# A change to a kernel

A Trainium2 kernel in Tile for eight cores. Each change is traced through the code before it is run; then its result is given, and at the end why.

## The inputs

From the reference program:

~~~python
D_MODEL = 1024
BATCH = 1
SEQ = 512
DEPTH = 2
N_A = DEPTH // 2
N_B = DEPTH - N_A
PLE_DIM = 256
SSM_WIDTH = D_MODEL
SSM_GROUP = 16
SSM_GROUPS = SSM_WIDTH // SSM_GROUP
SSM_STATE = 64
SSM_CHUNK = 128
DT_MIN = 0.001
DT_MAX = 0.1
HEAD_DIM = 64
V_DIM = 2 * HEAD_DIM
N_HEADS = D_MODEL // V_DIM
ATTN_WIDTH = N_HEADS * V_DIM
Q_BLOCK = 128
REL_BUCKETS = 32
REL_MAX_EXACT = REL_BUCKETS // 2
REL_MAX_DIST = 128
EPS = 1e-6
NEG_INF = -1e30
kernel_name = "yoco_s5_diffattn_hybrid"
_drawn_inputs = setup_float32
def setup_float32(seed: int = 0) -> dict:
    key = jax.random.key(0)
    ks = iter(jax.random.split(key, 40))
    def nrm(shape, std):
        return jax.random.normal(next(ks), shape, jnp.float32) * std
    def gain(shape):
        return 1.0 + nrm(shape, 0.02)
    E, G, P, C = SSM_WIDTH, SSM_GROUPS, SSM_STATE, SSM_GROUP
    inp = {}
    inp['x'] = nrm((BATCH, SEQ, D_MODEL), 1.0)
    inp['p'] = nrm((DEPTH, BATCH, SEQ, PLE_DIM), 1.0)
    inp['a_norm_g'] = gain((N_A, D_MODEL))
    inp['a_w_in'] = nrm((N_A, D_MODEL, 2 * E), D_MODEL ** -0.5)
    inp['a_lam_re'] = -0.5 + nrm((N_A, G, P), 0.01)
    inp['a_lam_im'] = jnp.float32(math.pi) * jnp.arange(P, dtype=jnp.float32) + nrm((N_A, G, P), 0.01)
    inp['a_log_dt'] = jax.random.uniform(next(ks), (N_A, G), jnp.float32, math.log(DT_MIN), math.log(DT_MAX))
    inp['a_b_re'] = nrm((N_A, G, P, C), (2 * C) ** -0.5)
    inp['a_b_im'] = nrm((N_A, G, P, C), (2 * C) ** -0.5)
    inp['a_c_re'] = nrm((N_A, G, C, P), 0.5)
    inp['a_c_im'] = nrm((N_A, G, C, P), 0.5)
    inp['a_d'] = nrm((N_A, E), 1.0)
    inp['a_w_glu'] = nrm((N_A, E, 2 * E), E ** -0.5)
    inp['a_w_out'] = nrm((N_A, E, D_MODEL), E ** -0.5)
    inp['kv_norm_g'] = gain((D_MODEL,))
    inp['w_k'] = nrm((D_MODEL, N_HEADS * 2 * HEAD_DIM), D_MODEL ** -0.5)
    inp['w_v'] = nrm((D_MODEL, N_HEADS * V_DIM), D_MODEL ** -0.5)
    inp['k_norm_g'] = gain((HEAD_DIM,))
    inp['b_norm_g'] = gain((N_B, D_MODEL))
    inp['b_w_in'] = nrm((N_B, D_MODEL, N_HEADS * 2 * HEAD_DIM + ATTN_WIDTH), D_MODEL ** -0.5)
    inp['b_q_norm_g'] = gain((N_B, HEAD_DIM))
    inp['b_lam_q1'] = nrm((N_B, HEAD_DIM), 0.1)
    inp['b_lam_k1'] = nrm((N_B, HEAD_DIM), 0.1)
    inp['b_lam_q2'] = nrm((N_B, HEAD_DIM), 0.1)
    inp['b_lam_k2'] = nrm((N_B, HEAD_DIM), 0.1)
    inp['b_subln_g'] = gain((N_B, V_DIM))
    inp['b_w_out'] = nrm((N_B, ATTN_WIDTH, D_MODEL), ATTN_WIDTH ** -0.5)
    inp['rel_bias'] = nrm((REL_BUCKETS, N_HEADS), 0.5)
    inp['ple_w_proj'] = nrm((DEPTH, PLE_DIM, D_MODEL), 0.5 * PLE_DIM ** -0.5)
    inp['ple_w_gate'] = nrm((DEPTH, D_MODEL, D_MODEL), D_MODEL ** -0.5)
    return inp
def setup_float32(seed=0):
    import zlib
    import numpy as np
    out = dict(_drawn_inputs(seed))
    spreads = {}
    factors = {'a_norm_g': 7.872,
     'a_lam_re': 8.0,
     'kv_norm_g': 5.733,
     'k_norm_g': 8.0,
     'b_norm_g': 5.893,
     'b_q_norm_g': 8.0,
     'b_lam_q1': 5.462,
     'b_lam_k1': 8.0,
     'b_subln_g': 8.0}
    for name, (base, spread) in spreads.items():
        noise = np.random.default_rng([zlib.crc32(name.encode()), seed]).standard_normal(out[name].shape)
        drawn = base * np.exp(spread * noise) if base else spread * noise
        out[name] = __import__('jax').numpy.asarray(drawn.astype(out[name].dtype))
    for name, factor in factors.items():
        out[name] = (out[name] * factor).astype(out[name].dtype)
    return out
def setup_inputs():
    return {k: jnp.asarray(v).astype(jnp.bfloat16) for k, v in setup_float32(0).items()}
~~~

## The kernel

This version passes the check below.

~~~python
import math
import ml_dtypes
import numpy as np
import concourse.bass as bass
import concourse.tile as tile
from concourse import mybir
F32 = mybir.dt.float32
F16 = mybir.dt.float16
BF = mybir.dt.bfloat16
A = mybir.AluOpType
AF = mybir.ActivationFunctionType
AX = mybir.AxisListType
GROUPS = [list(range(8))]
EPS = 1e-6
LAM_INIT = 0.8 - 0.6 * math.exp(-0.3)
TWO_PI = 6.283185
def input_shard_spec():
    s = ("core_a", "core_b", "hbm")
    return {
        "x": (None, s, None),
        "p": (None, None, s, None),
        "a_lam_re": (None, s, None),
        "a_lam_im": (None, s, None),
        "a_log_dt": (None, s),
        "a_b_re": (None, s, None, None),
        "a_b_im": (None, s, None, None),
        "a_c_re": (None, s, None, None),
        "a_c_im": (None, s, None, None),
        "a_d": (None, s),
        "w_k": (None, s),
        "w_v": (None, s),
        "rel_bias": (None, s),
    }
def _bucket(rel):
    n = max(rel, 0)
    if n < 16:
        return n
    nf = np.float32(n)
    v = np.log(nf / np.float32(16)) / np.float32(math.log(128 / 16)) * np.float32(16)
    return min(16 + int(np.float32(v)), 31)
def _consts():
    c = np.zeros((128, 73), np.float32)
    c[:, 0:9] = np.arange(9)[None]
    c[:, 9:73] = np.arange(1, 65)[None]
    oh = np.zeros((33, 640), np.float32)
    for x in range(640):
        rel = 511 - x
        if rel >= 0:
            oh[_bucket(rel), x] = 1
        else:
            oh[32, x] = 1
    sel = np.zeros((2, 8, 4, 128), np.float32)
    for t in range(4):
        for c_ in range(2):
            sel[:, 2 * t + c_, t, 64 * c_ : 64 * c_ + 64] = 1
    return c, oh, sel.reshape(16, 512)
def kernel(tc, ins, outs):
    nc = tc.nc
    out = outs[0]
    V, S, G, PE, SP = nc.vector, nc.scalar, nc.gpsimd, nc.tensor, nc.sync
    cst_np, oh_np, sel_np = _consts()
    cst_d = nc.inline_tensor(cst_np, name="cst")
    oh_d = nc.inline_tensor(oh_np.astype(ml_dtypes.bfloat16), name="onehot")
    sel_d = nc.inline_tensor(sel_np.astype(ml_dtypes.bfloat16), name="sel")
    id_d = nc.inline_tensor(np.eye(128).astype(ml_dtypes.bfloat16), name="ident")
    from contextlib import ExitStack
    with ExitStack() as es:
        sb = es.enter_context(tc.sbuf_pool(name="sb", bufs=1))
        rot = es.enter_context(tc.sbuf_pool(name="rot", bufs=2))
        ps = es.enter_context(tc.psum_pool(name="ps", bufs=4))
        psS = es.enter_context(tc.psum_pool(name="psS", bufs=1))
        dr = es.enter_context(tc.tile_pool(name="dr", bufs=1, space=bass.MemoryType.DRAM))
        es.enter_context(nc.allow_non_contiguous_dma(reason="small parameter layouts"))
        es.enter_context(nc.allow_low_precision(reason="fp16 activations"))
        def bank(name, shape=None, dt=F32):
            return ps.tile(shape or [128, 512], dt, name=name, tag="b")
        ET = mybir.EngineType
        es.enter_context(
            tc.manual_schedule(engines={ET.Activation, ET.SP, ET.PE, ET.DVE, ET.Pool})
        )
        I32 = mybir.dt.int32
        AG = dict(repeat="R p f -> S p R f")
        A2A = dict(rearrange="R p S f -> S p R f")
        def open_(dsts, stream):
            cm = tc.collective(replica_groups=GROUPS, shared_outs=dsts, sems=len(dsts), stream=stream)
            return cm, cm.__enter__(), dsts
        def send_(opened, srcs, between=None, **kw):
            cm, cc, dsts = opened
            incs = []
            for d, s_, rs in zip(dsts, srcs, cc.sems):
                if incs and between:
                    between()
                incs.append(cc.remote_dma_broadcast_einops(d, s_, remote_sem=rs, **kw))
            for d, rs, inc in zip(dsts, cc.sems, incs):
                cc.wait_inc(rs, inc, acquire=[d])
            cm.__exit__(None, None, None)
        xt0 = sb.tile([128, 2, 8, 4, 64], F16, name="xt0")
        yallt = sb.tile([128, 2, 8, 256], F16, name="yallt")
        yall = [yallt[:, h] for h in range(2)]
        y2a = sb.tile([128, 8, 64], F16, name="y2a")
        xallt = sb.tile([128, 2, 8, 4, 64], F16, name="xallt")
        xall = [xallt[:, h] for h in range(2)]
        stall = sb.tile([128, 8, 2, 64], F16, name="stall")
        o2a = sb.tile([128, 8, 64], F16, name="o2a")
        V1 = sb.tile([16, 128], BF, name="V1")
        ldt = sb.tile([4, 2], BF, name="ldt")
        cst = sb.tile([128, 73], F32, name="cst")
        bt = sb.tile([128, 2, 4, 16], BF, name="bt")
        ct_n = sb.tile([128, 2, 64], BF, name="ct_n")
        xo = sb.tile([64, 1024], BF, name="xo")
        idb = sb.tile([128, 128], BF, name="idb")
        SP.dma_start(out=xo[:], in_=ins["x"][0])
        S.dma_start(out=idb[:], in_=id_d[:, :])
        SP.dma_start(out=V1[0:4, :], in_=ins["a_lam_re"][0].rearrange("(q g) p -> q (g p)", g=2))
        SP.dma_start(out=V1[4:8, :], in_=ins["a_lam_im"][0].rearrange("(q g) p -> q (g p)", g=2))
        S.dma_start(out=V1[8:16, :], in_=ins["a_norm_g"][0].rearrange("(k p) -> k p", p=128))
        G.dma_start(out=ldt[:], in_=ins["a_log_dt"][0, :].rearrange("(q g) -> q g", g=2))
        G.dma_start(out=cst[:], in_=cst_d[:, :])
        c0 = open_([xt0[:, h].rearrange("p r k t -> p r (k t)") for h in range(2)], "c0")
        pid = SP.partition_id()
        wuz = sb.tile([128, 8, 2, 128], BF, name="wuz", tag="wa")
        win = ins["a_w_in"][0].rearrange("(k p) n -> p k n", p=128)
        for h in range(2):
            SP.dma_start(out=wuz[:, :, h], in_=win[:, :, bass.ds(pid * 128 + 1024 * h, 128)])
        for r, nm in enumerate(("a_c_re", "a_c_im")):
            SP.dma_start(out=ct_n[:, r], in_=ins[nm][0].rearrange("g c p -> (g c) p"))
        for r, nm in enumerate(("a_b_re", "a_b_im")):
            SP.dma_start(out=bt[:, r], in_=ins[nm][0].rearrange("(q g) p c -> (g p) q c", g=2))
        wproj = sb.tile([128, 2, 2, 1024], BF, name="wproj")
        V2 = sb.tile([20, 128], BF, name="V2")
        rb = sb.tile([33, 1], BF, name="rb")
        lv = sb.tile([1, 4, 64], BF, name="lv")
        V.memset(rb[:], -1e30)
        two = lambda ap: ap.unsqueeze(1).to_broadcast([1, 2, 64])
        SP.dma_start(out=V2[0:8, :], in_=ins["kv_norm_g"].rearrange("(k p) -> k p", p=128))
        SP.dma_start(out=V2[8:16, :], in_=ins["b_norm_g"][0].rearrange("(k p) -> k p", p=128))
        SP.dma_start(out=V2[16:17, :], in_=ins["b_subln_g"][0:1, :])
        SP.dma_start(out=V2[17:18, :].rearrange("o (h d) -> o h d", h=2), in_=two(ins["b_q_norm_g"][0:1, :]))
        SP.dma_start(out=V2[18:19, :].rearrange("o (h d) -> o h d", h=2), in_=two(ins["k_norm_g"][:].unsqueeze(0)))
        SP.dma_start(out=V2[19:20, :], in_=ins["a_d"][0:1, :])
        SP.dma_start(out=rb[0:32, :], in_=ins["rel_bias"][:, :])
        dum = sb.tile([128, 1], F32, name="dum")
        V.memset(dum[:], 1.0)
        dum2 = sb.tile([128, 1], F32, name="dum2")
        def preload(f):
            S.activation(dum2[:], dum[:], f)
        preload(AF.Exp)
        W = sb.tile([128, 2, 9, 2, 16, 4], F16, name="W")
        KB = sb.tile([128, 8, 128], F16, name="KB")
        XW = sb.tile([128, 2, 8, 4, 2, 16], F16, name="XW")
        id16 = sb.tile([128, 128], F16, name="id16")
        ones = sb.tile([128, 128], BF, name="ones")
        bones = sb.tile([128, 128], BF, name="bones")
        k64 = sb.tile([1, 128], BF, name="k64")
        G.memset(W[:], 0.0)
        G.memset(KB[:], 0.0)
        V.memset(XW[:], 0.0)
        wm = sb.tile([128, 512], BF, name="wm")
        V.memset(wm[:], 0.0)
        V.memset(ones[:], 1.0)
        V.memset(k64[:], 64.0)
        mgc = sb.tile([128, 2], F32, name="mgc")
        V.memset(mgc[:, 0:1], 0.25 * TWO_PI)
        V.memset(bones[:], 0.0)
        V.memset(bones[0:64, 0:64], 1.0)
        V.memset(bones[64:128, 64:128], 1.0)
        S4 = [psS.tile([128, 512], F32, name=f"S4{i}", tag=f"S4{i}") for i in range(4)]
        wbank = [S4[0][:]]
        def warm(n):
            for _ in range(n):
                PE.matmul(wbank[0], lhsT=ones[:], rhs=wm[:], start=True, stop=True)
        ncst = cst[:, 0:9]
        mcst = cst[:, 9:73]
        ssx = sb.tile([64, 1], F32, name="ssx")
        rsx = sb.tile([64, 1], F32, name="rsx")
        junk = rot.tile([128, 1024], BF, name="junk", tag="big")
        xn = sb.tile([64, 1024], F16, name="xn")
        ldw = sb.tile([4, 2, 64], BF, name="ldw")
        V.tensor_copy(ldw[:], ldt[:].unsqueeze(2).to_broadcast([4, 2, 64]))
        V.scalar_tensor_tensor(junk[0:64, :], xo[:], 1.0, xo[:], A.mult, A.mult, accum_out=ssx[:])
        vps = bank("vps", [128, 20], BF)
        warm(3)
        PE.transpose(vps[:, 0:16], V1[:], idb[0:16, 0:16])
        PE.transpose(vps[:, 16:20], ldw[:].rearrange("q g p -> q (g p)"), idb[0:4, 0:4])
        warm(6)
        pv = sb.tile([128, 20], F32, name="pv")
        V.tensor_copy(pv[:], vps[:])
        V.tensor_copy(id16[:], idb[:])
        lr, li, g_a, ld = pv[:, 0:4], pv[:, 4:8], pv[:, 8:16], pv[:, 16:20]
        dt_ = sb.tile([128, 4], F32, name="dt_")
        S.activation(dt_[:], ld, AF.Exp)
        aa = sb.tile([128, 4], F32, name="aa")
        th = sb.tile([128, 4], F32, name="th")
        na = sb.tile([128, 9, 4], F32, name="na")
        mg = sb.tile([128, 9, 4], F32, name="mg")
        MAGIC = 12582912.0
        angS = sb.tile([128, 2, 36], F32, name="angS")
        rndS = sb.tile([128, 2, 36], F32, name="rndS")
        bc_n = lambda ap: ap.unsqueeze(2).to_broadcast([128, 9, 4])
        bc_q = lambda ap: ap.unsqueeze(1).to_broadcast([128, 9, 4])
        angSv = angS[:, 0].rearrange("p (n q) -> p n q", n=9)
        hvx = sb.tile([64, 1], F32, name="hvx")
        ntx = sb.tile([64, 1], F32, name="ntx")
        V.tensor_scalar(ssx[:], ssx[:], 1.0 / 1024, EPS, A.mult, A.add)
        V.tensor_tensor(aa[:], lr, dt_[:], A.mult)
        V.scalar_tensor_tensor(th[:], li, 1.0 / (2 * math.pi), dt_[:], A.mult, A.mult)
        V.tensor_scalar(rsx[:].bitcast(I32), ssx[:].bitcast(I32), -0.5, 1597463007.0, A.mult, A.add)
        V.tensor_tensor(na[:], bc_n(ncst), bc_q(aa[:]), A.mult)
        V.tensor_tensor(angSv, bc_n(ncst), bc_q(th[:]), A.mult)
        V.tensor_scalar(hvx[:], ssx[:], -0.5, None, A.mult)
        V.tensor_scalar(angS[:, 1], angS[:, 0], 0.25, None, A.add)
        V.scalar_tensor_tensor(ntx[:], rsx[:], rsx[:], hvx[:], A.mult, A.mult)
        V.tensor_scalar(rndS[:], angS[:], MAGIC, -MAGIC, A.add, A.add)
        V.scalar_tensor_tensor(rsx[:], ntx[:], 1.5, rsx[:], A.add, A.mult)
        V.tensor_tensor(angS[:], angS[:], rndS[:], A.subtract)
        V.scalar_tensor_tensor(ntx[:], rsx[:], rsx[:], hvx[:], A.mult, A.mult)
        S.activation(mg[:], na[:], AF.Exp)
        preload(AF.Sin)
        scS = sb.tile([128, 2, 36], F32, name="scS")
        S.activation(scS[:], angS[:], AF.Sin, scale=TWO_PI)
        t8 = sb.tile([128, 4], F32, name="t8")
        t8r = sb.tile([128, 4], F32, name="t8r")
        G.tensor_scalar(t8[:], th[:], 8.0, None, A.mult)
        G.tensor_scalar(t8r[:], t8[:], MAGIC, -MAGIC, A.add, A.add)
        G.tensor_tensor(t8[:], t8[:], t8r[:], A.subtract)
        ang = sb.tile([128, 2, 256], F32, name="ang")
        rnd = sb.tile([128, 2, 256], F32, name="rnd")
        G.tensor_tensor(
            ang[:, 0].rearrange("p (q k) -> p q k", q=4),
            t8[:].unsqueeze(2).to_broadcast([128, 4, 64]),
            mcst.unsqueeze(1).to_broadcast([128, 4, 64]),
            A.mult,
        )
        G.tensor_scalar(rnd[:, 0], ang[:, 0], MAGIC, -MAGIC, A.add, A.add)
        fm = sb.tile([128, 8, 4], F32, name="fm")
        nr, den, f1, f2, f3, f4, fr, fi = (fm[:, i] for i in range(8))
        V.tensor_tensor(f1, lr, lr, A.mult)
        V.scalar_tensor_tensor(rsx[:], ntx[:], 1.5, rsx[:], A.add, A.mult)
        V.tensor_tensor(f2, li, li, A.mult)
        V.tensor_scalar(xn[:], xo[:], rsx[:], None, A.mult)
        V.tensor_tensor(den, f1, f2, A.add)
        V.reciprocal(den, den)
        pw = sb.tile([128, 2, 36], F32, name="pw")
        V.tensor_tensor(
            pw[:], scS[:], mg[:].rearrange("p n q -> p (n q)").unsqueeze(1).to_broadcast([128, 2, 36]), A.mult
        )
        Ai = pw[:, 0].rearrange("p (n q) -> p n q", n=9)
        Ar = pw[:, 1].rearrange("p (n q) -> p n q", n=9)
        pws = sb.tile([128, 3, 9, 4], F16, name="pws")
        xh0 = [sb.tile([128, 4, 64], F16, name=f"xh0{h}") for h in range(2)]
        xtp = [bank(f"xtp{h}", [128, 4, 64], F16) for h in range(2)]
        for k in range(8):
            PE.transpose(xtp[k // 4][:, k % 4], xn[:, k * 128 : (k + 1) * 128], id16[0:64, 0:64])
        warm(3)
        V.tensor_tensor(
            xh0[0][:], xtp[0][:], g_a[:, 0:4].unsqueeze(2).to_broadcast([128, 4, 64]), A.mult
        )
        for k in range(4):
            S.mul(xh0[1][:, k], xtp[1][:, k], g_a[:, 4 + k : 5 + k])
        S.mul(pws[:, 0], Ar, 1.0 / 64)
        S.mul(pws[:, 1], Ai, -1.0 / 64)
        S.mul(pws[:, 2], Ar, -1.0 / 64)
        V.tensor_scalar(nr, Ar[:, 1], -1.0, None, A.add)
        V.tensor_tensor(f2, Ai[:, 1], li, A.mult)
        V.tensor_tensor(f1, nr, lr, A.mult)
        V.tensor_tensor(f3, Ai[:, 1], lr, A.mult)
        V.tensor_tensor(f4, nr, li, A.mult)
        V.tensor_tensor(f1, f1, f2, A.add)
        V.tensor_tensor(f3, f3, f4, A.subtract)
        V.scalar_tensor_tensor(fr, f1, 64.0, den, A.mult, A.mult)
        V.scalar_tensor_tensor(fi, f3, 64.0, den, A.mult, A.mult)
        R = sb.tile([128, 4, 2, 64], F32, name="R")
        def rot_setup():
            G.tensor_copy(
                R[:].rearrange("p q r k -> p q (r k)"),
                mg[:, 8].unsqueeze(2).to_broadcast([128, 4, 128]),
            )
            G.memset(R[:, :, :, 0:1], 0.0)
            G.tensor_tensor(ang[:, 0], ang[:, 0], rnd[:, 0], A.subtract)
        send_(c0, [xh0[h][:].rearrange("p k t -> p (k t)") for h in range(2)], between=rot_setup, **AG)
        c1 = open_(yall, "c1")
        wg = sb.tile([128, 8, 2, 128], BF, name="wg")
        pt = sb.tile([64, 2, 256], BF, name="pt")
        wout = sb.tile([128, 8, 1024], BF, name="wout", tag="wo")
        wgate = sb.tile([128, 8, 1024], BF, name="wgate", tag="wgt")
        wkv = sb.tile([128, 8, 2, 128], BF, name="wkv")
        wqz = sb.tile([128, 8, 2, 128], BF, name="wqz")
        oh = sb.tile([33, 640], BF, name="oh")
        sel = sb.tile([16, 512], BF, name="sel")
        S.copy(pt[0:1, 0, 0:1], xh0[1][0:1, 3, 63:64])
        SP.dma_start(out=pt[:], in_=ins["p"][:, 0].rearrange("l t d -> t l d"))
        wglu = ins["a_w_glu"][0].rearrange("(k p) n -> p k n", p=128)
        for h in range(2):
            SP.dma_start(out=wg[:, :, h], in_=wglu[:, :, bass.ds(pid * 128 + 1024 * h, 128)])
        wo_r = ins["a_w_out"][0].rearrange("(k p) n -> p k n", p=128)
        wgt_r = ins["ple_w_gate"][0].rearrange("(k p) n -> p k n", p=128)
        for h in range(2):
            SP.dma_start(out=wout[:, 4 * h : 4 * h + 4], in_=wo_r[:, 4 * h : 4 * h + 4])
        SP.dma_start(out=oh[:], in_=oh_d[:, :])
        for i, nm in enumerate(("b_lam_q1", "b_lam_k1", "b_lam_q2", "b_lam_k2")):
            SP.dma_start(out=lv[:, i], in_=ins[nm][0:1, :])
        SP.dma_start(out=sel[:], in_=sel_d[:, :])
        sc = sb.tile([128, 3, 4, 64], F16, name="sc")
        scf = sc[:].rearrange("p s q k -> p s (q k)")
        ctp = bank("ctp", [128, 2, 128], BF)
        for r in range(2):
            PE.transpose(ctp[0:64, r], ct_n[:, r], idb[:])
            PE.transpose(ctp[64:128, r], ct_n[:, r], idb[:])
        CP = sb.tile([128, 2, 16, 4], BF, name="CP")
        for g2 in range(2):
            pr = slice(64 * g2, 64 * g2 + 64)
            S.copy(
                CP[pr].rearrange("p r c q -> p r q c"),
                ctp[pr].rearrange("p r (q g c) -> p r q g c", q=4, g=2)[:, :, :, g2],
            )
        S.activation(ang[:, 1], ang[:, 0], AF.Abs)
        S.activation(scf[:, 0], ang[:, 0], AF.Sin, scale=TWO_PI)
        S.activation(scf[:, 1], ang[:, 1], AF.Sin, scale=-TWO_PI, bias=mgc[:, 0:1])
        S.activation(scf[:, 2], ang[:, 0], AF.Sin, scale=-TWO_PI)
        gg = sb.tile([128, 7, 8, 4], F32, name="gg")
        b8 = lambda ap: ap.unsqueeze(1).to_broadcast([128, 8, 4])
        V.tensor_tensor(gg[:, 3], Ar[:, 0:8], b8(fr), A.mult)
        V.tensor_tensor(gg[:, 4], Ai[:, 0:8], b8(fi), A.mult)
        V.tensor_tensor(gg[:, 5], Ar[:, 0:8], b8(fi), A.mult)
        V.tensor_tensor(gg[:, 6], Ai[:, 0:8], b8(fr), A.mult)
        V.tensor_tensor(gg[:, 0], gg[:, 3], gg[:, 4], A.subtract)
        V.tensor_tensor(gg[:, 1], gg[:, 5], gg[:, 6], A.add)
        V.tensor_scalar(gg[:, 2], gg[:, 1], -1.0, None, A.mult)
        TX = sb.tile([128, 4, 8, 4, 16], F16, name="TX")
        def cprod(eng, dst, coef, mat, n):
            eng.tensor_tensor(
                dst,
                coef.unsqueeze(3).to_broadcast([128, n, 4, 16]),
                mat.unsqueeze(1).to_broadcast([128, n, 4, 16]),
                A.mult,
            )
        def cadd(eng, dst, T, r):
            for g2 in range(2):
                pr = slice(64 * g2, 64 * g2 + 64)
                eng.tensor_tensor(
                    dst[pr, r, :, :, g2].rearrange("p n q c -> p (n q) c"),
                    T[pr, 2 * r].rearrange("p n q c -> p (n q) c"),
                    T[pr, 2 * r + 1].rearrange("p n q c -> p (n q) c"),
                    A.add,
                )
        XS = sb.tile([128, 2, 8, 128], F16, name="XS")
        def xs_transpose(xp, r, n0, n1):
            for n in range(n0, n1):
                PE.transpose(xp[:, n - n0], XW[:, r, n].rearrange("p q g c -> p (q g c)"), id16[:])
        def wprod(eng, dst, coef, mat):
            eng.tensor_tensor(
                dst,
                coef.unsqueeze(2).to_broadcast([128, 9, 16, 4]),
                mat.unsqueeze(1).to_broadcast([128, 9, 16, 4]),
                A.mult,
            )
        def wadd(eng, r):
            for g2 in range(2):
                pr = slice(64 * g2, 64 * g2 + 64)
                eng.tensor_tensor(
                    W[pr, r, :, g2].rearrange("p n c q -> p n (c q)"),
                    TW[pr, 2 * r].rearrange("p n c q -> p n (c q)"),
                    TW[pr, 2 * r + 1].rearrange("p n c q -> p n (c q)"),
                    A.add,
                )
        TW = sb.tile([128, 4, 9, 16, 4], F16, name="TW", tag="wb")
        cprod(G, TX[:, 3], gg[:, 1], bt[:, 0], 8)
        cprod(G, TX[:, 2], gg[:, 0], bt[:, 1], 8)
        wprod(G, TW[:, 0], pws[:, 0], CP[:, 0])
        wprod(G, TW[:, 1], pws[:, 1], CP[:, 1])
        wadd(G, 0)
        cprod(V, TX[:, 0], gg[:, 0], bt[:, 0], 8)
        cprod(V, TX[:, 1], gg[:, 2], bt[:, 1], 8)
        cadd(V, XW, TX, 0)
        cadd(V, XW, TX, 1)
        wprod(V, TW[:, 2], pws[:, 2], CP[:, 1])
        warm(4)
        pu = bank("pu")
        def pu_half(h):
            for k in range(4 * h, 4 * h + 4):
                PE.matmul(pu[:], lhsT=wuz[:, k, 0], rhs=xt0[:, k // 4, :, k % 4], start=k == 0, stop=k == 7)
        u = sb.tile([128, 8, 64], F16, name="u")
        pu_half(0)
        xp0 = bank("xp0", [128, 8, 128], F16)
        xs_transpose(xp0, 0, 0, 8)
        S.copy(XS[:, 0], xp0[:])
        pu_half(1)
        V.tensor_copy(u[:], pu[:].rearrange("p (k j) -> p j k", j=8))
        xp1 = [bank(f"xp1{h}", [128, 4, 128], F16) for h in range(2)]
        for h in range(2):
            xs_transpose(xp1[h], 1, 4 * h, 4 * h + 4)
        S.copy(XS[:, 1, 0:4], xp1[0][:])
        V.tensor_copy(XS[:, 1, 4:8], xp1[1][:])
        wprod(V, TW[:, 3], pws[:, 1], CP[:, 0])
        wadd(V, 1)
        for r in range(2):
            for j in range(8):
                for q in range(4):
                    rows = slice(32 * q, 32 * q + 32)
                    PE.matmul(
                        S4[q][:, r * 64 : r * 64 + 64],
                        lhsT=XS[rows, r, 7 - j],
                        rhs=u[rows, j],
                        start=j == 0,
                        stop=j == 7,
                    )
        Sv = sb.tile([128, 4, 2, 64], F16, name="Sv")
        for q in range(4):
            S.copy(Sv[:, q].rearrange("p r k -> p (r k)"), S4[q][:, 0:128])
        preload(AF.Gelu_apprx_tanh)
        P1 = sb.tile([128, 4, 2, 64], F16, name="P1")
        P2 = sb.tile([128, 4, 2, 64], F16, name="P2")
        gt = sb.tile([128, 4, 2, 64], F16, name="gt")
        H = sb.tile([128, 4, 2, 64], F16, name="H")
        Q1 = sb.tile([128, 4, 2, 64], F16, name="Q1")
        Q2 = sb.tile([128, 4, 2, 64], F16, name="Q2")
        def hv(t_, h):
            return t_[:, 2 * h : 2 * h + 2]
        def fl(t_, h):
            return hv(t_, h).rearrange("p q r k -> p (q r k)")
        def rotate(d1, d2, src, h):
            sch = sc[:, :, 2 * h : 2 * h + 2]
            V.tensor_tensor(hv(d2, h)[:, :, 0], hv(src, h)[:, :, 1], sch[:, 0], A.mult)
            V.tensor_tensor(hv(d2, h)[:, :, 1], hv(src, h)[:, :, 0], sch[:, 2], A.mult)
            V.tensor_tensor(
                hv(d1, h), hv(src, h), sch[:, 1].unsqueeze(2).to_broadcast([128, 2, 2, 64]), A.mult
            )
        rotate(P1, P2, Sv, 0)
        rotate(P1, P2, Sv, 1)
        V.tensor_tensor(hv(P1, 0), hv(P1, 0), hv(P2, 0), A.add)
        V.tensor_tensor(hv(P1, 1), hv(P1, 1), hv(P2, 1), A.add)
        V.tensor_tensor_scan(fl(gt, 0), fl(R, 0), fl(P1, 0), 0.0, A.mult, A.add)
        V.tensor_tensor_scan(fl(gt, 1), fl(R, 1), fl(P1, 1), 0.0, A.mult, A.add)
        rotate(Q1, Q2, gt, 0)
        V.tensor_tensor(hv(H, 0), hv(Q1, 0), hv(Q2, 0), A.subtract)
        rotate(Q1, Q2, gt, 1)
        V.tensor_tensor(hv(H, 1), hv(Q1, 1), hv(Q2, 1), A.subtract)
        vp2 = bank("vp2", [128, 20], BF)
        PE.transpose(vp2[:], V2[:], idb[0:20, 0:20])
        pv2 = sb.tile([128, 20], F32, name="pv2")
        S.copy(pv2[:], vp2[:])
        g_kv, g_b = pv2[:, 0:8], pv2[:, 8:16]
        g_sub, g_q, g_k, dcol = (pv2[:, 16 + i : 17 + i] for i in range(4))
        pz = bank("pz")
        def pz_part(k0, k1):
            for k in range(k0, k1):
                PE.matmul(pz[:], lhsT=wuz[:, k, 1], rhs=xt0[:, k // 4, :, k % 4], start=k == 0, stop=k == 7)
        pz_part(0, 5)
        kp = bank("kp", [128, 8, 32])
        for q in range(4):
            for r in range(2):
                PE.matmul(
                    kp[32 * q : 32 * q + 32],
                    lhsT=XW[:, r, 0, q].rearrange("p g c -> p (g c)"),
                    rhs=W[:, r, 0:8, :, :, q].rearrange("p n g c -> p n (g c)"),
                    start=r == 0,
                    stop=r == 1,
                )
        pz_part(5, 8)
        for q in range(4):
            rows = slice(32 * q, 32 * q + 32)
            S.copy(KB[rows, :, 32 * q : 32 * q + 32], kp[rows])
        did = sb.tile([128, 128], F16, name="did")
        G.tensor_scalar(did[:], id16[:], dcol, None, A.mult)
        G.tensor_tensor(KB[:, 0], KB[:, 0], did[:], A.add)
        tz = sb.tile([128, 512], F32, name="tz", tag="f2a")
        S.activation(tz[:], pz[:], AF.Tanh, scale=0.5)
        yp = bank("yp", [128, 8, 64])
        for tau in range(8):
            PE.matmul(
                yp[:, tau:8], lhsT=KB[:, tau], rhs=u[:, 0 : 8 - tau], start=tau == 0, stop=False,
                skip_group_check=True,
            )
        for q2 in range(2):
            for r in range(2):
                for j in range(8):
                    for q in (2 * q2, 2 * q2 + 1):
                        PE.matmul(
                            yp[32 * q : 32 * q + 32, j, 1:64],
                            lhsT=W[:, r, j + 1, :, :, q].rearrange("p g c -> p (g c)"),
                            rhs=H[:, q, r, 0:63],
                            start=False,
                            stop=(q2 == 1 and r == 1 and j == 7),
                            skip_group_check=True,
                        )
        y = [sb.tile([128, 256], F16, name=f"y{h}") for h in range(2)]
        for h in range(2):
            S.activation(
                y[h][:].rearrange("p (k j) -> p j k", j=8), yp[:, :, 32 * h : 32 * h + 32], AF.Gelu_apprx_tanh
            )
        send_(c1, [y[h][:] for h in range(2)], **AG)
        c2 = open_([y2a[:]], "c2")
        zz = sb.tile([128, 512], F32, name="zz", tag="f2b")
        V.scalar_tensor_tensor(zz[:], tz[:], 1.0, pz[:], A.add, A.mult)
        def transpose_own(dst, src, n, ident, dt):
            tp = bank("tpo", [128, n, 64], dt)
            for k in range(n):
                PE.transpose(tp[:, k], src[:, k * 128 : (k + 1) * 128], ident[0:64, 0:64])
            S.copy(dst, tp[:])
        xoT = sb.tile([128, 8, 64], BF, name="xoT")
        transpose_own(xoT[:], xo[:], 8, idb, BF)
        pTt = []
        for l in range(2):
            pT = sb.tile([128, 2, 64], BF, name=f"pT{l}")
            transpose_own(pT[:], pt[:, l], 2, idb, BF)
            pTt.append(pT)
        pp = [sb.tile([128, 8, 64], F16, name=f"pp{l}") for l in range(2)]
        def ple_proj(l):
            pps = bank("pps", [128, 8, 64])
            for c in range(8):
                for k in range(2):
                    PE.matmul(
                        pps[:, c],
                        lhsT=wproj[:, l, k, c * 128 : (c + 1) * 128],
                        rhs=pTt[l][:, k],
                        start=k == 0,
                        stop=k == 1,
                    )
            S.mul(pp[l][:], pps[:], 0.5)
        warm(3)
        line = sb.tile([128, 640], BF, name="line")
        for h in range(2):
            lp = bank("lp", [128, 320])
            PE.matmul(
                lp[:], lhsT=rb[:].to_broadcast([33, 128]), rhs=oh[:, 320 * h : 320 * h + 320],
                start=True, stop=True,
            )
            S.copy(line[:, 320 * h : 320 * h + 320], lp[:])
        S.copy(wproj[0:1, 0, 0, 0:1], line[0:1, 639:640])
        SP.dma_start(out=wproj[:, 0], in_=ins["ple_w_proj"][0].rearrange("(k p) n -> p k n", p=128))
        SP.dma_start(out=wgate[:, 0:3], in_=wgt_r[:, 0:3])
        scr = dr.tile([128 * 640], BF, name="scr")
        TB = sb.tile([128, 512], BF, name="TB")
        skew = scr[127 : 127 + 128 * 639].rearrange("(p f) -> p f", f=639)[:, 0:512]
        lp2 = sb.tile([1, 2, 64], F32, name="lp2")
        V.tensor_tensor(lp2[:], lv[:, 0::2], lv[:, 1::2], A.mult)
        lse = sb.tile([1, 2], F32, name="lse")
        V.reduce_sum(lse[:], lp2[:], axis=AX.X)
        gsub = sb.tile([128, 1], F32, name="gsub")
        V.tensor_scalar(gsub[:], g_sub, 0.5 * (1.0 - LAM_INIT), None, A.mult)
        gq8 = sb.tile([128, 1], F32, name="gq8")
        V.tensor_scalar(gq8[:], g_q, 0.125, None, A.mult)
        y2 = sb.tile([128, 8, 64], F16, name="y2")
        y2f = y2[:].rearrange("p s f -> p (s f)")
        for h in range(2):
            pgb = bank("pgb", [128, 256])
            pga = bank("pga", [128, 256])
            for k in range(8):
                PE.matmul(pgb[:], lhsT=wg[:, k, 1], rhs=yall[h][:, k], start=k == 0, stop=k == 7)
            for k in range(8):
                PE.matmul(pga[:], lhsT=wg[:, k, 0], rhs=yall[h][:, k], start=k == 0, stop=k == 7)
            tb = rot.tile([128, 256], F32, name="tb")
            S.activation(tb[:], pgb[:], AF.Tanh, scale=0.5)
            ts_ = slice(256 * h, 256 * h + 256)
            V.scalar_tensor_tensor(tb[:], tb[:], 1.0, zz[:, ts_], A.add, A.mult)
            V.scalar_tensor_tensor(y2f[:, ts_], tb[:], 0.25, pga[:], A.mult, A.mult)
        ple_proj(0)
        warm(5)
        send_(c2, [y2[:]], **A2A)
        c3 = open_([xall[h].rearrange("p r k t -> p r (k t)") for h in range(2)], "c3")
        V.tensor_copy(wgate[0:1, 3, 0:1], y2[0:1, 7, 63:64])
        SP.dma_start(out=wgate[:, 3:4], in_=wgt_r[:, 3:4])
        SP.dma_start(out=wgate[:, 4:8], in_=wgt_r[:, 4:8])
        SP.dma_start(out=scr[:].rearrange("(p f) -> p f", f=640), in_=line[:])
        SP.dma_start(out=wkv[:, :, 0, :], in_=ins["w_k"].rearrange("(k p) n -> p k n", p=128))
        bwin = ins["b_w_in"][0].rearrange("(k p) n -> p k n", p=128)
        SP.dma_start(out=wqz[:, :, 0], in_=bwin[:, :, bass.ds(pid * 128, 128)])
        wkvf = sb.tile([128, 8, 2, 128], F16, name="wkvf")
        wqzf = sb.tile([128, 8, 2, 128], F16, name="wqzf", tag="wb")
        def square64(sq, xs, h):
            S.activation(sq[:, 4 * h : 4 * h + 4], xs, AF.Square)
        def sumsq64(sp_, sq, h):
            for c in range(4 * h, 4 * h + 4):
                PE.matmul(sp_[:], lhsT=ones[:], rhs=sq[:, c], start=c == 0, stop=c == 7)
        def meansq64(sp_, name):
            ms = sb.tile([128, 64], F32, name=name + "ms")
            V.tensor_scalar(ms[:], sp_[:], 1.0 / 1024, EPS, A.mult, A.add)
            return ms
        def mm64(o_, w, act, c0, c1):
            for c in range(c0, c1):
                for k in range(8):
                    PE.matmul(
                        o_[:, c - c0],
                        lhsT=w[:, k, c * 128 : (c + 1) * 128],
                        rhs=act[:, k],
                        start=k == 0,
                        stop=k == 7,
                    )
        def layer_tail(res, wo, act, wgt, l, name, x2, final):
            ppl = pp[l]
            x1 = sb.tile([128, 8, 64], F16, name=name + "x1", tag="tx1")
            sq = sb.tile([128, 8, 64], BF, name=name + "sq1", tag="tsq")
            nss = bank(name + "ss", [128, 64])
            for h in range(2):
                cs = slice(4 * h, 4 * h + 4)
                po = bank(name + "po", [128, 4, 64])
                mm64(po, wo, act, 4 * h, 4 * h + 4)
                V.tensor_tensor(x1[:, cs], po[:], res(h), A.add)
                square64(sq, x1[:, cs], h)
            sumsq64(nss, sq, 0)
            xp_ = sb.tile([128, 8, 64], F16, name=name + "xp", tag="txp")
            G.tensor_tensor(xp_[:], x1[:], ppl[:], A.add)
            pgs = [bank(name + "pg", [128, 4, 64]) for h in range(2)]
            for kh in range(2):
                for c in range(8):
                    for k in range(4 * kh, 4 * kh + 4):
                        PE.matmul(
                            pgs[c // 4][:, c % 4], lhsT=wgt[:, k, c * 128 : (c + 1) * 128], rhs=x1[:, k],
                            start=k == 0 and c % 4 == 0, stop=k == 7, skip_group_check=True,
                        )
                    if kh == 0 and c == 3:
                        sumsq64(nss, sq, 1)
            ms = meansq64(nss, name + "n1")
            rs = sb.tile([128, 64], F32, name=name + "n1r")
            hv_ = sb.tile([128, 64], F32, name=name + "hv")
            nt_ = sb.tile([128, 64], F32, name=name + "nt")
            V.tensor_scalar(hv_[:], nss[:], -0.5 / 1024, -0.5 * EPS, A.mult, A.add)
            V.tensor_scalar(rs[:].bitcast(I32), ms[:].bitcast(I32), -0.5, 1597463007.0, A.mult, A.add)
            for _ in range(2):
                V.tensor_tensor(nt_[:], rs[:], rs[:], A.mult)
                V.tensor_tensor(nt_[:], nt_[:], hv_[:], A.mult)
                V.scalar_tensor_tensor(rs[:], nt_[:], 1.5, rs[:], A.add, A.mult)
            if x2 is None:
                final.base(xp_)
                warm(4)
            else:
                warm(6)
            ths = []
            for h in range(2):
                gt_ = rot.tile([128, 4, 64], F32, name=name + "gt", tag="tgt")
                th_ = rot.tile([128, 4, 64], F16, name=name + "th", tag="tth")
                V.tensor_tensor(gt_[:], pgs[h][:], rs[:].unsqueeze(1).to_broadcast([128, 4, 64]), A.mult)
                S.activation(th_[:], gt_[:], AF.Tanh, scale=0.5)
                ths.append(th_)
            for h in range(2):
                cs = slice(4 * h, 4 * h + 4)
                V.tensor_tensor(ths[h][:], ths[h][:], ppl[:, cs], A.mult)
                if x2 is not None:
                    V.tensor_tensor(x2[h], ths[h][:], xp_[:, cs], A.add)
                else:
                    final(h, ths[h])
        x2t = [sb.tile([128, 4, 64], F16, name=f"x2t{h}") for h in range(2)]
        layer_tail(
            lambda h: xoT[:, 4 * h : 4 * h + 4], wout, y2a, wgate, 0, "A", [x2t[0][:], x2t[1][:]], None
        )
        send_(c3, [x2t[h][:].rearrange("p k t -> p (k t)") for h in range(2)], **AG)
        c3s = open_([stall[:].rearrange("p r s t -> p r (s t)")], "c3s")
        def fold(eng, dst, src, g, i, k0, k1):
            eng.tensor_tensor(
                dst[:, k0:k1, i], src[:, k0:k1, i], g[:, k0:k1].unsqueeze(2).to_broadcast([128, k1 - k0, 128]), A.mult
            )
        sq2 = sb.tile([128, 8, 64], BF, name="sq2", tag="tsq")
        n2ss = bank("n2ss", [128, 64])
        for h in range(2):
            square64(sq2, x2t[h][:], h)
            sumsq64(n2ss, sq2, h)
        preload(AF.Sqrt)
        warm(3)
        fold(V, wkvf, wkv, g_kv, 0, 0, 4)
        ms2 = meansq64(n2ss, "n2")
        iv2 = sb.tile([128, 64], F32, name="iv2")
        st = sb.tile([128, 2, 64], F16, name="st")
        V.reciprocal(iv2[:], ms2[:])
        V.tensor_scalar(st[:, 1].bitcast(BF), ms2[:], EPS, None, A.mult)
        S.activation(st[:, 0], iv2[:], AF.Sqrt)
        S.copy(wkv[0:1, 0, 1, 0:1], st[0:1, 0, 0:1])
        SP.dma_start(out=wkv[:, :, 1, :], in_=ins["w_v"].rearrange("(k p) n -> p k n", p=128))
        SP.dma_start(out=TB[:], in_=skew)
        SP.dma_start(out=wqz[:, :, 1], in_=bwin[:, :, bass.ds(pid * 128 + 1024, 128)])
        send_(c3s, [st[:].rearrange("p s t -> p (s t)")], **AG)
        for k in range(4, 8):
            G.tensor_scalar(wqzf[:, k, 0], wqz[:, k, 0], g_b[:, k : k + 1], None, A.mult)
        c4 = open_([o2a[:]], "c4")
        r2all = stall[:, :, 0]
        e2row = stall[0:1, :, 1].bitcast(BF)
        fold(V, wqzf, wqz, g_b, 0, 0, 4)
        fold(V, wkvf, wkv, g_kv, 0, 4, 8)
        e2c = sb.tile([1, 512], BF, name="e2c")
        V.tensor_copy(e2c[:].rearrange("o (r t) -> o r t", r=8), e2row)
        fold(V, wkvf, wkv, g_kv, 1, 0, 4)
        fold(V, wkvf, wkv, g_kv, 1, 4, 8)
        wout2 = sb.tile([128, 8, 1024], BF, name="wout2", tag="wo")
        wgate2 = sb.tile([128, 8, 1024], BF, name="wgate2", tag="wgt")
        SP.dma_start(out=wout2[:], in_=ins["b_w_out"][0].rearrange("(k p) n -> p k n", p=128))
        SP.dma_start(out=wproj[:, 1], in_=ins["ple_w_proj"][1].rearrange("(k p) n -> p k n", p=128))
        SP.dma_start(out=wgate2[:], in_=ins["ple_w_gate"][1].rearrange("(k p) n -> p k n", p=128))
        o2 = sb.tile([128, 8, 64], F16, name="o2")
        o2f = o2[:].rearrange("p s f -> p (s f)")
        stt, scr_ps = {}, {}
        lo, hi, al = slice(0, 256), slice(256, 512), slice(0, 512)
        pk, pq = bank("pk"), bank("pq")
        sqs = [sb.tile([128, 512], BF, name=nm + "sq") for nm in "kq"]
        raw = [sb.tile([128, 512], F32, name=nm + "raw", tag=t) for nm, t in (("k", "f2a"), ("q", "f2b"))]
        for h in range(2):
            for i, (o_, w) in enumerate(((pk, wkvf), (pq, wqzf))):
                for k in range(4):
                    PE.matmul(
                        o_[:], lhsT=w[:, 4 * h + k, 0], rhs=xall[h][:, :, k],
                        start=h + k == 0, stop=h == 1 and k == 3,
                    )
                if h == 1:
                    S.activation(sqs[i][:], o_[:], AF.Square)
        def proj(o_, w, k0, k1):
            for k in range(k0, k1):
                PE.matmul(o_[:], lhsT=w[:, k, 1], rhs=xall[k // 4][:, :, k % 4], start=k == 0, stop=k == 7)
        kqss = bank("kqss", [128, 16])
        for t in range(4):
            PE.matmul(
                kqss[:, 4 * t : 4 * t + 4], lhsT=e2c[:, 128 * t : 128 * t + 128], rhs=k64[:, 0:4], start=t == 0,
                stop=False, skip_group_check=True,
            )
        def kq_sums(i):
            for t in range(4):
                PE.matmul(
                    kqss[:, 4 * t + 2 * i : 4 * t + 2 * i + 2], lhsT=sqs[i][:, 128 * t : 128 * t + 128],
                    rhs=bones[:, 0:128:64], start=False, stop=True, skip_group_check=True,
                )
        ivn = [sb.tile([128, 8], F32, name=f"ivn{i}") for i in range(2)]
        rn = [sb.tile([128, 8], F32, name=f"rn{i}") for i in range(2)]
        rhl = [sb.tile([128, 2, 8], BF, name=f"rhl{i}") for i in range(2)]
        rTs = [sb.tile([16, 128], BF, name=f"rTs{i}") for i in range(2)]
        kT = sb.tile([128, 512], F16, name="kT")
        qT = sb.tile([128, 512], F16, name="qT")
        pvt = bank("pvt")
        rT = bank("rT", [16, 2, 128], BF)
        vT = sb.tile([128, 8, 64], F16, name="vT")
        def rnorm(i):
            V.reciprocal(
                ivn[i][:].rearrange("p (t c) -> p t c", t=4),
                kqss[:].rearrange("p (t i c) -> p t i c", t=4, i=2)[:, :, i],
            )
            S.activation(rhl[i][:, 0], ivn[i][:], AF.Sqrt, scale=64.0)
            S.activation(rn[i][:], ivn[i][:], AF.Sqrt, scale=64.0)
            V.tensor_tensor(rhl[i][:, 1], rn[i][:], rhl[i][:, 0], A.subtract)
        def rspread(i):
            PE.transpose(rT[:, i], rhl[i][:].rearrange("p h n -> p (h n)"), idb[:])
            V.tensor_copy(rTs[i][:], rT[:, i])
        def rrows(i):
            for t in range(4):
                PE.matmul(
                    S4[2 + i][:, 128 * t : 128 * t + 128],
                    lhsT=sel[:, 128 * t : 128 * t + 128], rhs=rTs[i][:], start=True, stop=True,
                )
        def score_bias(St, b):
            for c in range(2):
                PE.matmul(
                    St[c], lhsT=idb[:], rhs=TB[:, 384 - 128 * b : 512], start=True, stop=False, skip_group_check=True
                )
        St3 = [S4[c][:] for c in range(2)]
        St2 = [S4[2 + c][:, 0:384] for c in range(2)]
        kq_sums(0)
        rnorm(0)
        proj(pvt, wkvf, 0, 2)
        S.mul(raw[0][:], pk[:], g_k)
        kq_sums(1)
        rnorm(1)
        S.mul(raw[1][:], pq[:], gq8[:])
        S.activation(lse[:], lse[:], AF.Exp)
        score_bias(St3, 3)
        rspread(0)
        proj(pvt, wkvf, 2, 4)
        rspread(1)
        rrows(0)
        proj(pvt, wkvf, 4, 5)
        rrows(1)
        proj(pvt, wkvf, 5, 8)
        V.tensor_tensor(kT[:], raw[0][:], S4[2][:], A.mult)
        for hs in (hi, lo):
            V.tensor_tensor(qT[:, hs], raw[1][:, hs], S4[3][:, hs], A.mult)
        V.tensor_tensor(vT[:], pvt[:].rearrange("p (r t) -> p r t", r=8), r2all, A.mult)
        for k in range(8):
            S.mul(wqzf[:, k, 1], wqz[:, k, 1], g_b[:, k : k + 1])
        nl1 = sb.tile([1, 1], F32, name="nl1")
        nl2 = sb.tile([1, 2], BF, name="nl2")
        nlam = sb.tile([128, 1], F32, name="nlam")
        G.tensor_tensor(nl1[:], lse[:, 1:2], lse[:, 0:1], A.subtract)
        G.tensor_scalar(nl1[:], nl1[:], -LAM_INIT, None, A.add)
        G.tensor_copy(nl2[:, 0:1], nl1[:])
        G.tensor_tensor(nl2[:, 1:2], nl1[:], nl2[:, 0:1], A.subtract)
        def scores(St, b):
            n = 128 * (b + 1)
            qs = slice(128 * b, 128 * b + 128)
            for c in range(2):
                d_ = slice(64 * c, 64 * c + 64)
                PE.matmul(St[c], lhsT=qT[d_, qs], rhs=kT[d_, 0:n], start=False, stop=True, skip_group_check=True)
            scr_ps[b] = St
        scores(St3, 3)
        score_bias(St2, 2)
        scores(St2, 2)
        pvb = bank("pvb")
        pv_ = pvb[:].bitcast(F16)[:, 0:512].rearrange("p (t d) -> p t d", t=4)
        vv = sb.tile([128, 4, 128], F16, name="vv")
        for t in range(4):
            PE.transpose(pv_[:, t], vT[:, 2 * t : 2 * t + 2].rearrange("p r t -> p (r t)"), id16[:])
        S.copy(vv[:], pv_)
        z_ = sb.tile([128, 8, 64], F32, name="z_")
        zf = z_[:].rearrange("p r t -> p (r t)")
        e_ = sb.tile([128, 512], F32, name="e_", tag="f2c")
        zz2 = sb.tile([128, 512], F32, name="zz2")
        SM = sb.tile([128, 4, 2], F32, name="SM")
        RR = sb.tile([128, 4, 2], F32, name="RR")
        rat = sb.tile([128, 4], F32, name="rat")
        SSO = sb.tile([128, 6, 4], F32, name="SSO")
        def exps(b):
            n = 128 * (b + 1)
            nm, St = stt[b], scr_ps[b]
            E = sb.tile([128, 2, n], F16, name=f"E{b}")
            for c in range(2):
                S.activation(
                    E[:, c], St[c], AF.Exp, bias=nm[:, c : c + 1], accum_out=SM[:, b, c : c + 1]
                )
            stt[b] = E
        def probs(b):
            n = 128 * (b + 1)
            E = stt[b]
            P = rot.tile([128, 512], BF, name="P")
            V.scalar_tensor_tensor(P[:, 0:n], E[:, 1], rat[:, b : b + 1], E[:, 0], A.mult, A.add)
            tp = S4[0 if b % 2 else 2][:].bitcast(BF)[:, 0:512].rearrange("p (k q) -> p k q", k=4)
            for kb in range(b + 1):
                PE.transpose(tp[:, kb], P[:, kb * 128 : kb * 128 + 128], idb[:])
            stt[b] = tp
        def pv_copy(b, copy):
            tp = stt[b]
            PT = rot.tile([128, 4, 128], BF, name="PT")
            copy(PT[:, 0 : b + 1], tp[:, 0 : b + 1])
            for kb in range(b + 1):
                PE.matmul(op[b], lhsT=PT[:, kb], rhs=vv[:, kb], start=kb == 0, stop=kb == b)
        def squares(b):
            sq = rot.tile([128, 128], BF, name="osq")
            S.activation(sq[:], op[b], AF.Square, accum_out=SSO[:, 0, b : b + 1])
        s10 = bank("s10")
        pz2 = bank("pz2")
        s1 = [s10, bank("s11")]
        St1 = [s1[c][:, 0:256] for c in range(2)]
        St0 = [s1[c][:, 256:384] for c in range(2)]
        op = {3: S4[1][:, 0:128], 2: S4[3][:, 0:128], 1: pvb[:, 256:384], 0: s1[1][:, 384:512]}
        for b, St in ((1, St1), (0, St0)):
            score_bias(St, b)
            scores(St, b)
        nlp = pvb[:, 384:385]
        for i in range(2):
            PE.matmul(nlp, lhsT=ones[0:1, :], rhs=nl2[:, i : i + 1], start=i == 0, stop=i == 1)
        proj(pz2, wqzf, 0, 8)
        def max_part(b, c):
            if c == 0:
                stt[b] = sb.tile([128, 2], F32, name=f"nm{b}")
            V.tensor_reduce(stt[b][:, c : c + 1], scr_ps[b][c], axis=AX.X, op=A.max, negate=True)
        def recip(b):
            V.reciprocal(RR[:, b, 1:2], SM[:, b, 1:2])
        def ratio(b):
            V.scalar_tensor_tensor(rat[:, b : b + 1], RR[:, b, 1:2], nlam[:], SM[:, b, 0:1], A.mult, A.mult)
        max_part(3, 0)
        max_part(3, 1)
        exps(3)
        max_part(2, 0)
        max_part(2, 1)
        exps(2)
        V.tensor_copy(nlam[:], nlp[:])
        recip(3)
        max_part(1, 0)
        ratio(3)
        max_part(1, 1)
        exps(1)
        probs(3)
        recip(2)
        max_part(0, 0)
        ratio(2)
        max_part(0, 1)
        exps(0)
        probs(2)
        pv_copy(3, S.copy)
        recip(1)
        V.tensor_tensor(z_[:], pz2[:].rearrange("p (r t) -> p r t", r=8), r2all, A.mult)
        ratio(1)
        probs(1)
        pv_copy(2, S.copy)
        S.activation(e_[:], zf, AF.Tanh, scale=0.5)
        G.tensor_scalar(e_[:], e_[:], 1.0, gsub[:], A.add, A.mult)
        G.tensor_tensor(zz2[:], e_[:], zf, A.mult)
        preload(AF.Sqrt)
        squares(3)
        recip(0)
        ratio(0)
        pv_copy(1, V.tensor_copy)
        probs(0)
        squares(2)
        pv_copy(0, V.tensor_copy)
        squares(1)
        squares(0)
        ss_, el, l0, r_ = (SSO[:, i] for i in range(4))
        V.tensor_copy(l0, SM[:, :, 0])
        V.scalar_tensor_tensor(el, l0, 128.0 * EPS, l0, A.mult, A.mult)
        warm(6)
        V.tensor_tensor(r_, ss_, el, A.add)
        V.reciprocal(r_, r_)
        S.activation(r_, r_, AF.Sqrt, scale=128.0)
        on = sb.tile([128, 4, 128], F16, name="on")
        for b in (0, 1, 2, 3):
            if b % 2:
                S.mul(on[:, b], op[b], r_[:, b : b + 1])
            else:
                V.tensor_scalar(on[:, b], op[b], r_[:, b : b + 1], None, A.mult)
        oT = [bank(f"oT{h}", [128, 2, 128], F16) for h in range(2)]
        for b in range(4):
            PE.transpose(oT[b // 2][:, b % 2], on[:, b], id16[:])
        for h in range(2):
            qs = slice(256 * h, 256 * h + 256)
            V.tensor_tensor(o2f[:, qs], oT[h][:].rearrange("p b q -> p (b q)"), zz2[:, qs], A.mult)
        send_(c4, [o2[:]], **A2A)
        preload(AF.Tanh)
        ple_proj(1)
        warm(4)
        fin = [sb.tile([64, 512], BF, name=f"fin{h}") for h in range(2)]
        tpf = []
        def flip(h, src, first):
            for c in range(4):
                PE.matmul(
                    tpf[h][:, 128 * c : 128 * c + 128], lhsT=src[:, c], rhs=id16[:], start=first and c == 0,
                    stop=not first, skip_group_check=True,
                )
        def finish(h, gate):
            flip(h, gate, False)
            (S.copy if h == 0 else V.tensor_copy)(fin[h][:], tpf[h][:])
        def base(xp_):
            tpf.extend(bank(f"tpf{i}", [64, 512]) for i in range(2))
            for h in range(2):
                flip(h, xp_[:, 4 * h : 4 * h + 4], True)
        finish.base = base
        layer_tail(lambda h: x2t[h][:], wout2, o2a, wgate2, 1, "B", None, finish)
        fallt = sb.tile([64, 2, 8, 512], BF, name="fallt", tag="wo")
        fall = [fallt[:, h] for h in range(2)]
        c5 = open_(fall, "c5")
        send_(c5, [fin[h][:] for h in range(2)], **AG)
        outr = out[0].rearrange("(r p) d -> p r d", p=64)
        for h in range(2):
            SP.dma_start(out=outr[:, :, 512 * h : 512 * h + 512], in_=fall[h])
~~~

## The check

Each version is built for the chip and then run in the instruction-level simulator with its race detector on. The run must end, and the outputs must be finite and agree with the reference within bounds. A version can fail by a data race, a semaphore race, a deadlock, NaN or inf, wrong values, a read of memory that it has not written, or a refusal by the build. The simulator fills memory that was never written with NaN and refuses most reads of bytes that still belong to an earlier tile. Tile gives a tile its slot at its first write; tiles of one tag take their slots in the order in which the code first writes them, while other ready work may be reordered; a deadlock over slots is found when the kernel is built.

## Change 1, to the kernel above

~~~diff
--- before.py
+++ after.py
@@ -4,6 +4,7 @@
 import concourse.bass as bass
 import concourse.tile as tile
 from concourse import mybir
+from concourse.replica_groups import PhysicalAddress, get_dma_mask_from_physical, logical_to_physical_core_id
 F32 = mybir.dt.float32
 F16 = mybir.dt.float16
 BF = mybir.dt.bfloat16
@@ -929,8 +930,22 @@
         layer_tail(lambda h: x2t[h][:], wout2, o2a, wgate2, 1, "B", None, finish)
         fallt = sb.tile([64, 2, 8, 512], BF, name="fallt", tag="wo")
         fall = [fallt[:, h] for h in range(2)]
-        c5 = open_(fall, "c5")
-        send_(c5, [fin[h][:] for h in range(2)], **AG)
+        with tc.collective(replica_groups=GROUPS, shared_outs=fall, sems=2, stream="c5") as c5:
+            for arm in tc.SwitchCoreId([ET.Pool], n=128):
+                rank = arm.logical % 8
+                first = arm.logical - rank
+                chip = [logical_to_physical_core_id(first + r) for r in range(8)]
+                to = PhysicalAddress.from_phys(chip[0])
+                masks = [get_dma_mask_from_physical(c, chip[0]) for c in chip]
+                for h in range(2):
+                    c5.remote_dma(
+                        fall[h][:, rank], fin[h][:], remote_sem=c5.sems[h],
+                        pid=to.pnc, routing_id=to.rid, dma_engine_mask=masks[rank],
+                    )
+                if rank == 0:
+                    for h in range(2):
+                        c5.wait_inc(c5.sems[h], sum(m.bit_count() for m in masks), acquire=[fall[h]])
         outr = out[0].rearrange("(r p) d -> p r d", p=64)
-        for h in range(2):
-            SP.dma_start(out=outr[:, :, 512 * h : 512 * h + 512], in_=fall[h])
+        with tc.If(pid == 0):
+            for h in range(2):
+                SP.dma_start(out=outr[:, :, 512 * h : 512 * h + 512], in_=fall[h])
~~~

### Trace

1. The diff in order.
 - Import hunk: adds `PhysicalAddress`, `get_dma_mask_from_physical` and `logical_to_physical_core_id`.
 - Final gather: removes `open_(fall, "c5")` and `send_(c5, ...)`. Adds a collective on stream `c5` with `sems=2`, a `SwitchCoreId` over Pool with `n=128`, per-arm `remote_dma` from `fin[h]` to `fall[h][:, rank]`, and `wait_inc` only where `rank == 0`. Touches `fallt` (tag "wo"), `fin`, and two semaphores.
 - Output store: the two `SP.dma_start` into `outr` now stand inside `with tc.If(pid == 0)`.

2. Imports. The names are used only inside the arms. `chip` has eight physical ids, `masks` eight masks, and `to` is the address of the first core of the group. Nothing in memory changes here.

3. Arms by hand. For logical 0: rank = 0, first = 0, `chip` covers logical 0..7, and the destination is `fall[h][:, 0]` on logical 0. For logical 3: rank = 3, first = 0, destination `fall[h][:, 3]` on logical 0 with `masks[3]`. For logical 7: rank = 7, destination slot 7. For logical 127: rank = 7, first = 120, which is not reached with eight cores in `GROUPS = [list(range(8))]`. The slots 0..7 are disjoint, so no two senders overlap.

4. Shapes. `fallt` is [64, 2, 8, 512] BF, so `fall[h]` is [64, 8, 512] and `fall[h][:, rank]` is [64, 512]. `fin[h]` is [64, 512] BF. Source and destination match in shape and dtype, both in SBUF, and no cast is asked of the DMA. Pool issuing the transfer touches no PSUM. This closes on the two tile declarations.

5. Semaphore count. Is the wait equal to what arrives? Each `remote_dma` for half h names `remote_sem=c5.sems[h]` and a mask. On core 0, eight transfers raise each semaphore once per sender. The waited value is `sum(m.bit_count() for m in masks)`, which is one increment per engine named in each sender's mask, summed over r = 0..7. The Trainium skill states that a DMA's semaphore counts participating engines, and that only the full count means all data landed. The full sum is waited here, so no partial count satisfies it, provided `remote_dma` increments once per mask bit; its body is not printed. The two halves have separate semaphores, so one half's increments cannot fill the other's wait.

6. Ranks 1..7. Do they wait on something that never comes? Their `c5.sems` receive no remote increment, and their arms have no `wait_inc`. They hang on nothing in the printed lines. The ready handshake of `tc.collective(... shared_outs=fall ...)` is not printed beyond its call, and the call has the same arguments as `open_` makes.

7. Slot reuse. `fallt` shares tag "wo" with `wout2`, in a `bufs=1` pool. Could a peer write into core 0 while `mm64(po, wo, act, ...)` still reads `wout2`? The new collective names `shared_outs=fall` and stands after `layer_tail`, where `open_` stood. The release of `wout2` therefore has the same place to be ordered against the ready signal. On core 0 the acquire of `fall[h]` follows the wait. The removed block's `wait_inc(rs, inc, acquire=[d])` calls are replaced for rank 0 only.

8. Source order. `fin[0]` is written by `S.copy`, `fin[1]` by `V.tensor_copy`, both in `finish`. Pool's transfers read them, and Tile tracks a read after a write across engines. Nothing rewrites `fin` later, so a send still in flight has no later writer to race with.

9. Store on core 0. `pid = SP.partition_id()` was already made early and used in `bass.ds(pid * 128, 128)`. The store is on SP, so the condition lives on the same queue. On core 0, `fall[h]` holds [64, 8, 512], `outr[:, :, 512 * h : 512 * h + 512]` is [64, 8, 512], and h = 0, 1 cover all 1024 columns. With r = 0..7 and p = 0..63, all 512 rows are written. Core 0's output is complete, and ordered by the acquire on Pool followed by the SP read.

10. Store on cores 1..7. Who writes `out` there? Before the change every core ran both `SP.dma_start(out=outr[...], in_=fall[h])` with `fall` gathered from all eight. After it, for pid = 1 the condition is false and neither store runs; for pid = 4 the same; for pid = 7 the same. A search for other writers of `outs[0]`: `out = outs[0]` is used only in `outr = out[0].rearrange(...)`, and `outr` is written only under the `If`. So seven cores never write their `outs[0]`.

11. Does that matter to the check? The earlier code gathered the full 512 × 1024 result to all eight cores and stored it on each, which fits an output owned per core: eight cores storing to one shared tensor would be eight unordered writes to the same bytes. `input_shard_spec` says nothing of the output. The check wants outputs finite, and memory never written is NaN. If each core's output is compared, cores 1..7 give NaN. If only core 0's copy is read, step 9 says it is right. The printed lines do not say which copies are compared.

12. Remaining possibilities on the new lines. `tc.If` inside `manual_schedule` and a 128-way Pool switch are new control flow, and a refusal by the build is possible, but no printed line shows one. The riskiest access if it passes is the peers' write into the "wo" slot, closed by `shared_outs=fall` and rank 0's `acquire=[fall[h]]`.

13. Weighing. Counts, shapes and ordering on core 0 close as far as printed. The fault with the firmest ground is step 10: seven of eight output copies are left unwritten on every schedule, which surfaces as NaN wherever those copies are compared. Whether they are is the main uncertainty, so a pass through core 0 alone keeps real weight. The forecast is NaN in the output.

Verdict before the run: it produces NaN or inf (chance of passing: 40 in 100).

### Result

The version passed the check.

## Why change 1 passed

A near version read memory that it had not written, or went out of bounds:

~~~text
concourse.bass_interp.WorkerFailure: Worker process crashed during simulation: 2 (exit code 1), 3 (exit code 1), 4 (exit code 1), 5 (exit code 1), 6 (exit code 1), 7 (exit code 1)
Worker 2 raised RuntimeError: Attempt to read data for sbuf tensor fallt_1437 (id: 186) accessed memory that's potentially conflicting with
- wout2_959 (line 683, id: 123)
(The other workers' errors are in this exception's `raised`, and on stderr.)
~~~

From that version to this one:

~~~diff
--- before.py
+++ after.py
@@ -947,4 +947,5 @@
                         c5.wait_inc(c5.sems[h], sum(m.bit_count() for m in masks), acquire=[fall[h]])
         outr = out[0].rearrange("(r p) d -> p r d", p=64)
-        for h in range(2):
-            SP.dma_start(out=outr[:, :, 512 * h : 512 * h + 512], in_=fall[h])
+        with tc.If(pid == 0):
+            for h in range(2):
+                SP.dma_start(out=outr[:, :, 512 * h : 512 * h + 512], in_=fall[h])
~~~

The easiest place to break is `fallt`, tag "wo" in a pool with `bufs=1`: it takes the slot that `wout2` held. Only core 0 is written by the sends, since every arm passes `pid=to.pnc`, and only `if rank == 0:` declares a count with `acquire=[fall[h]]`. On cores 1 to 7 nothing ever writes `fallt`, so its bytes there still belong to `wout2`.

The line that keeps this right is `with tc.If(pid == 0):` around the two stores. Without it, the near version's `SP.dma_start(out=outr[...], in_=fall[h])` ran on every core, and the message lists workers 2 to 7 as crashed: worker 2's error names the read of `fallt_1437` against `wout2_959`. The condition is all that differs between the two versions.

On core 0, `wait_inc` itself executes nothing by default; it makes the later SP read of `fall[h]` wait for the declared count. Stores after the join wait for the largest count over the arms, which is rank 0's sum of mask bits. The slots `fall[h][:, rank]` for ranks 0 to 7 together cover `fall[h]`, so all of it is written before it is read. The pass also shows that the unwritten `out` on the other cores was not counted against this version.

The trace in hindsight. Step 13 led the forecast astray. Step 10's fact is right: "seven cores never write their `outs[0]`". Step 13 turned it into NaN although step 11 had left open "which copies are compared". That every core's copy counts was assumed; a condition written for core 0 alone, beside sends that all go to `chip[0]`, pointed to a result collected on one core.

The trace never asked what the condition protects: on cores 1 to 7 `fallt` has no writer, and an unconditional read would meet `wout2`'s bytes in tag "wo". Step 7 looked at that slot only for peers' writes into core 0. Step 12 then named that write as the riskiest access and did not consider the read that the condition keeps off the other cores. It also credited `acquire=[fall[h]]` with guarding that write, but the acquire orders only core 0's own later accesses of `fall[h]` after the count.

Step 9's "acquire on Pool" is loose: the wait is a declaration and the SP read itself carries it. Step 6 is right that ranks 1 to 7 have no `wait_inc` in their arms, yet the join pads their totals up to rank 0's.

To carry over. When a gather to all cores becomes a gather to one, check every later read of the destination on the cores that no longer receive: with a reused slot it meets the earlier tile's bytes unless those cores write the tile themselves first or the read is confined to the receiver.
